# A change to a kernel

A Trainium2 kernel in raw Bass. Each change is traced through the code before it is run; then its result is given, and at the end why.

## The inputs

From the reference program:

~~~python
D_MODEL = 1024
BATCH = 1
SEQ = 256
DEPTH = 2
N_BRANCH = 4
HEAD_DIM = 64
BRANCH_WIDTH = D_MODEL // N_BRANCH
N_HEADS = BRANCH_WIDTH // HEAD_DIM
NORM_EPS = 1e-6
RW_DECAY_LORA = 64
RW_AAA_LORA = 64
RW_GATE_LORA = 128
RW_DECAY_SCALE = 0.606531
RW_LN_EPS = 64e-5
SB_BLOCK = 128
RET_CHUNK = 128
RET_GN_EPS = 1e-5
ROPE_BASE = 10000.0
CONV_WIDTH = 31
CONV_LN_EPS = 1e-5
D_FF = 2816
N_EXPERTS = 8
TOP_K = 2
D_FF_EXPERT = 1408
MOE_BLOCK = 256
RW_IN = 3 * BRANCH_WIDTH + RW_DECAY_LORA + RW_AAA_LORA + RW_GATE_LORA
SB_IN = 3 * BRANCH_WIDTH
RET_IN = 4 * BRANCH_WIDTH
CONV_IN = 2 * BRANCH_WIDTH
N_IN = RW_IN + SB_IN + RET_IN + CONV_IN
MIX_SPLITS = [RW_IN, RW_IN + SB_IN, RW_IN + SB_IN + RET_IN]
RW_SPLITS = [BRANCH_WIDTH, 2 * BRANCH_WIDTH, 3 * BRANCH_WIDTH,
             3 * BRANCH_WIDTH + RW_DECAY_LORA, 3 * BRANCH_WIDTH + RW_DECAY_LORA + RW_AAA_LORA]
RMS_EPS = 1e-6
ROPE_THETA = 500000.0
SSD_HEAD_DIM = 64
SSD_D_INNER = D_MODEL
SSD_GROUPS = 4
def setup_inputs(seed=0):
    out = dict(first_inputs(seed))
    for name, value in second_inputs(seed + 1).items():
        if name != "x":
            out[name + "_2"] = value
    return out
def setup_inputs(seed=0):
    import zlib
    import numpy as np
    out = dict(_drawn_inputs(seed))
    spreads = {}
    factors = {'rw_k_k': 3.319,
     'rw_ln_b': 8.0,
     'sb_q_norm': 2.706,
     'conv_b': 6.321,
     'conv_ln_b': 8.0,
     'even_conv_b_2': 6.727,
     'even_q_norm_2': 8.0,
     'even_k_norm_2': 8.0,
     'odd_norm_w_2': 6.285,
     'odd_q_norm_2': 8.0,
     'odd_k_norm_2': 8.0}
    for name, (base, spread) in spreads.items():
        noise = np.random.default_rng([zlib.crc32(name.encode()), seed]).standard_normal(out[name].shape)
        drawn = base * np.exp(spread * noise) if base else spread * noise
        out[name] = jnp.asarray(drawn.astype(out[name].dtype))
    for name, factor in factors.items():
        out[name] = (out[name] * factor).astype(out[name].dtype)
    return out
~~~

## The kernel

This version passes the check below. Parts that the changes do not touch are left out, as marked.

~~~python
import concourse.bass as bass
from concourse import mybir
from contextlib import ExitStack
from collections import namedtuple
import numpy as np
F = mybir.dt.float32
U32 = mybir.dt.uint32
I32 = mybir.dt.int32
R = mybir.dt.float32r
ALU = mybir.AluOpType
ACT = mybir.ActivationFunctionType
AX = mybir.AxisListType
T = 256
# ... lines 14 to 18 left out
RAW = 6
# ... lines 20 to 53 left out
    for key, half, width in (("pr", 32, 64), ("pp", 8, 16)):
# ... lines 55 to 70 left out
    put("cp", np.tile(c, (2, 1)))
    put("sp", np.tile(s, (2, 1)))
    put("cpe", np.tile(c[:, PLACE], (2, 1)))
    put("spe", np.tile(s[:, PLACE], (2, 1)))
# ... lines 75 to 127 left out
MUL, ADD, SUB, MAX, MIN = ALU.mult, ALU.add, ALU.subtract, ALU.max, ALU.min
# ... lines 129 to 131 left out
    for piece in loads(w)[0]:
# ... lines 133 to 143 left out
SETS = (2, 2, 2, 1, 1, 1, 1, 1)
DENSE = 2
GROUPS = ((2,), (3, 4), (5, 6), (7,))
CHUNKS = ((0, 512), (512, 512), (1024, 384))
HALVES = (slice(0, 64), slice(64, 128))
def loads(w):
    out, at = [], {}
    def piece(name, j, src):
        at[name, j] = len(out)
        out.append(Load(src, src.shape[0] // 128, src.shape[1], None, sum(z.turn is None for z in out)))
    def expert_piece(name, j, W, r0, r1, c0, c1, turn):
        at[name, j] = len(out)
        out.append(Load(W[:, r0:r1, c0:c1], (r1 - r0) // 128, c1 - c0, turn, sum(z.turn == turn for z in out)))
    def cols(name, W, c0, c1):
        for j, c in enumerate(range(c0, c1, 256)):
            piece(name, j, W[:, c:min(c + 256, c1)])
    def mix(l):
        W = w["w_in"][l]
# ... lines 162 to 172 left out
    def up(name, w1, w3, j, nt):
        for k, W in ((1, w1), (3, w3)):
            piece(f"{name}.{k}", j, W[:, 256 * j:min(256 * j + 256, 128 * nt)])
# ... lines 176 to 184 left out
    def expert_up(p, ch):
        c0, width = CHUNKS[ch]
# ... lines 187 to 190 left out
        for half in range(2):
# ... lines 192 to 203 left out
    W = w["even_w_in_2"][0]
    cols("exbc", W, 1024, 3072)
# ... lines 206 to 213 stand in the diff
    cols("oqk", W, 0, 2048)
    cols("ov", W, 2048, 3072)
    cols("og", W, 3072, 4096)
    for k in range(4):
        piece("oo.2", k, w["odd_w_out_2"][0][256 * k:256 * k + 256, :])
# ... lines 219 to 222 left out
    def up(self, engine, *name):
        self.count[engine] += 1
        if name:
            assert name not in self.table, name
            self.table[name] = engine, self.count[engine]
        return self.sems[engine], 1
    def on(self, *name):
        engine, value = ("PE", 1) if self.known is None else self.known[name]
        return self.sems[engine], value
    def now(self, engine):
        return self.sems[engine], self.count[engine]
class Rehearsal:
    def then_inc(self, sem, n):
        return self
    def wait_ge(self, sem, n):
        return self
# ... lines 239 to 242 left out
def build(nc, w, shapes, cst, par, xT, outT):
    ctx = ExitStack()
    with ctx:
# ... lines 246 to 264 left out
        LOADS, li = loads({k: np.broadcast_to(np.float32(0), n) for k, n in shapes.items()})
# ... lines 266 to 268 left out
        v_in = [sem(f"placed_values_landed{i}") for i in range(2)]
        warm, first_half, c0_in, par_in, c1_in, c2_in, lora_in, out_done, expert_half = (
            sem(k) for k in ("warm_zeros", "first_half_landed", "c0_landed", "par_landed", "c1_landed", "c2_landed", "lora_landed", "out_landed", "expert_half_landed"))
        sems = {"PE": sem("tensor_done"), "V": sem("vector_done"), "A": sem("scalar_done"), "G": sem("gpsimd_done")}
        counts = [Counts(sems)]
        def up(engine, *name):
            return counts[0].up(engine, *name)
        def on(*name):
            return counts[0].on(*name)
        def now(engine):
            return counts[0].now(engine)
# ... lines 280 to 296 left out
        def c(k, p=128, p0=0):
            g, o, n = where[k]
            return CT[g][p0:p0 + p, o:o + n]
        def pc(k, j=0, p0=0, p1=128):
            o, n = poff[k]
            return P_[p0:p1, o + j:o + j + 1]
# ... lines 303 to 308 left out
        ident = c("id")
# ... lines 310 to 317 left out
        def mm(e, out, l, r, start):
            return e.matmul(out, l, r, start=start, stop=True, skip_group_check=True)
# ... lines 320 to 328 left out
        def stt(e, out, a, s, b, o0, o1):
            return e.scalar_tensor_tensor(out=out, in0=a, scalar=s, in1=b, op0=o0, op1=o1)
        def ts(e, out, a, s1, s2, o0, o1=None):
            return e.tensor_scalar(out, a, s1, None, o0) if o1 is None else e.tensor_scalar(out, a, s1, s2, o0, o1)
        def tanh2(e, out, x, bias=0.0):
            return e.activation(out, x, ACT.Tanh, bias=bias, scale=0.5)
        def copy(e, out, x, scale=1.0):
            return e.activation(out, x, ACT.Copy, scale=scale)
# ... lines 337 to 343 left out
            e.tensor_tensor(a, a, x, MUL).then_inc(*up("V"))
# ... lines 345 to 349 left out
            e.tensor_tensor(a, a, x, MUL).then_inc(*up("V"))
# ... lines 351 to 354 left out
        def sums(e, cols_, tiles):
# ... lines 356 to 359 left out
        def spread(e, b, rs, js):
            for q, j in enumerate(js):
                for i in range(2):
                    for h in range(2):
                        last = mm(e, b[64 * h:64 * h + 64, T * q + 128 * i:T * q + 128 * i + 128],
                                  rs[:, i, j, h:h + 1].broadcast_to([128, 64]), ident, True)
            return last
# ... lines 367 to 395 left out
        def round_part(e, i, q):
            z, to = in_halves(i, q, (parts_of(i)[0], raw_of(i)))
            copy(e, to[0], to[1]).then_inc(*up("A", z % "hi", i))
        def pool_free(e):
            if now("G")[1]:
                e.wait_ge(*now("G"))
        odd_late = [li["og", 2], li["og", 3]] + [li["oo.2", j] for j in range(4)]
        even_late = [li["eg", 0], li["eg", 1]] + [li["eo.2", j] for j in range(6)]
        pool_pieces = {li["xd", (p, half, 2)] for p in range(8) for half in range(2)} | set([] + odd_late)
        def rest_piece(e, i, engine):
            if engine == "G":
                pool_free(e)
            for q in range(2 if i in HALVED else 1):
                rest_part(e, i, q, engine)
# ... lines 410 to 434 left out
        def token(e, i, blk, b):
            wv, n = wts(i), LOADS[i].n
            if blk == 0:
                e.wait_ge(*on("lo", i))
            for k in range(8):
                last = mm3(e, b[:, 0:n], cut(H, lambda z: z[:, k, 128 * blk:128 * blk + 128]), cut(wv, lambda z: z[:, k, :]), k == 0)
            last.then_inc(*(up("PE", "used", i) if blk else up("PE", "half", i)))
# ... lines 442 to 453 left out
            e.tensor_tensor(SQ[:, 0:2, :], SQ[:, 0:2, :], SQ[:, 2 * j:2 * j + 2, :], ADD).then_inc(*up("V", "joined", n, j))
# ... lines 455 to 477 left out
        def begin_pe(e, n, pieces, between=None):
# ... lines 479 to 534 left out
            e.tensor_tensor(H[1][:, k:k + 2, :], tmp[:, k:k + 2, :], H[0][:, k:k + 2, :].bitcast(F), SUB).then_inc(*up("V", "H lo", n, k))
# ... lines 536 to 551 left out
        ar = Arena(0)
# ... lines 553 to 555 left out
        own = ar.at
# ... lines 557 to 566 left out
        Gm, Ym, AR = rw(2, 4, 256), rw(2, 4, 64), rw(2, 4, 2, 64)
# ... lines 568 to 604 left out
        def bulk_pe(e, l):
            def one(name, j, u):
# ... lines 607 to 611 left out
                column_tile(e, p, bank_of(u), H, 1).then_inc(*up("PE", "used", p))
# ... lines 613 to 728 left out
                e.tensor_tensor(BP[i][1], BV[i], BP[i][0].bitcast(F), SUB).then_inc(*up("V", "branch lo", l, i))
# ... lines 730 to 759 left out
                e.tensor_tensor(Mo, Mo, v, ADD).then_inc(*up("V", "merged", l, n))
# ... lines 761 to 798 left out
        def stick_dve(e, l):
# ... lines 800 to 816 left out
            for h in range(4):
                u, w_ = s_u[h % 2], s_w[h % 2]
# ... lines 819 to 830 left out
        def stick_act(e, l):
# ... lines 832 to 836 left out
            for h in range(4):
                u, w_ = s_u[h % 2], s_w[h % 2]
# ... lines 839 to 916 left out
            e.tensor_tensor(d, y, y, MUL).then_inc(*up("V", "heads squares", *key))
# ... lines 918 to 925 left out
            e.tensor_tensor(y, y, two(b), MUL).then_inc(*up("V"))
# ... lines 927 to 934 left out
            e.tensor_tensor(c_up[:, :, 30:286], acc, d, MUL).then_inc(*up("V"))
# ... lines 936 to 940 left out
                    e.wait_ge(sems["V"], now("V")[1] - 1)
# ... lines 942 to 948 left out
            e.tensor_tensor(d, acc, acc, MUL).then_inc(*up("V", "conv squares", l))
# ... lines 950 to 957 left out
            e.tensor_tensor(acc, acc, b[:, 0:T].unsqueeze(1).broadcast_to([128, 2, T]), MUL).then_inc(*up("V"))
# ... lines 959 to 974 left out
                e.tensor_tensor(s_, r_tm, r_t2, ADD).then_inc(*up("V", "rotated", l, i))
# ... lines 976 to 982 left out
                e.tensor_tensor(u[:, 0:256], b2[:, 0:256], dk, MUL).then_inc(*up("V"))
                e.tensor_tensor(u[:, 256:384], b2[:, 256:384], dk[:, 0:128], MUL).then_inc(*up("V", "ret masked", l, h))
# ... lines 985 to 1020 left out
        def rwkv_pe(e, l):
# ... lines 1022 to 1098 left out
            for q in range(4):
                o, j = 64 * (q % 2), q // 2
                hs = slice(o, o + 64)
                W, U = rtmp[hs, 0, :], rtmp[hs, 1, :]
# ... lines 1103 to 1135 left out
        def rwkv_act(e, l):
# ... lines 1137 to 1176 left out
            for q in range(4):
                hs = HALVES[q % 2]
                W, U = rtmp[hs, 0, :], rtmp[hs, 1, :]
# ... lines 1180 to 1192 left out
        def rwkv_dve(e, l):
# ... lines 1194 to 1199 left out
            e.tensor_tensor(rd[:, 6:8, :], pz[:, 6:8, 0:T], pz[:, 6:8, 1:T + 1], SUB).then_inc(*up("V"))
# ... lines 1201 to 1206 left out
            e.tensor_tensor(rd[:, 0:6, :], pz[:, 0:6, 0:T], pz[:, 0:6, 1:T + 1], SUB).then_inc(*up("V"))
# ... lines 1208 to 1226 left out
            e.tensor_tensor(rtmp, kk, kk, MUL).then_inc(*up("V", "kk squares", l))
            e.wait_ge(*on("Pi", l))
            e.tensor_tensor(cum, cum, sig, SUB).then_inc(*up("V", "decay before", l))
# ... lines 1230 to 1239 left out
            e.tensor_tensor(k, k, rtmp, MUL).then_inc(*up("V"))
# ... lines 1241 to 1243 left out
            e.tensor_tensor(kk, kk, two(b6), MUL).then_inc(*up("V"))
            e.wait_ge(*now("V"))
            e.tensor_tensor(be, kk, aa, MUL).then_inc(*up("V"))
            e.wait_ge(*now("V"))
            e.tensor_tensor(be, be, Pi, MUL).then_inc(*up("V", "beta", l))
            e.tensor_tensor(ka, k, Pi, MUL).then_inc(*up("V", "kappa", l))
# ... lines 1250 to 1254 left out
                e.tensor_tensor(AR[:, i, :, 0, :], ch(kk)[:, i], ch(Pm)[:, i], MUL).then_inc(*up("V"))
                e.tensor_tensor(AR[:, i, :, 1, :], ch(r)[:, i], ch(Pp)[:, i], MUL).then_inc(*up("V", "AR", l, i))
            yield
            e.wait_ge(*on("bonus sums", l))
            e.tensor_tensor(bon, two(b7), v, MUL).then_inc(*up("V", "bon", l))
# ... lines 1260 to 1272 left out
                    e.tensor_copy(Ym8[HALVES[q]], eye).then_inc(*up("V"))
                    e.tensor_copy(Xm[HALVES[q]], eye).then_inc(*(up("V", "eye", l) if q else up("V")))
# ... lines 1275 to 1281 left out
                    e.tensor_tensor(Am, m3(Gm)[:, :, 0:64], msk, MUL).then_inc(*up("V", "level mask", l, lv + 1))
                e.wait_ge(*on("X product", l, lv))
                e.tensor_tensor(Xm, Xm, eight(bx), SUB).then_inc(*up("V"))
                e.wait_ge(*on("Y product", l, lv))
                e.tensor_tensor(Ym8, Ym8, eight(by), SUB).then_inc(*up("V", "Y", l, lv))
                yield
            for q in range(4):
                hs = HALVES[q % 2]
                W = rtmp[hs, 0, :]
# ... lines 1291 to 1293 left out
                    e.tensor_tensor(W, W, b6[hs, 0:256], SUB).then_inc(*up("V", "W", l, q))
# ... lines 1295 to 1300 left out
                        e.tensor_tensor(St, St, ps, ADD).then_inc(*up("V"))
# ... lines 1302 to 1312 left out
            e.tensor_tensor(cum, cum, bon, ADD).then_inc(*up("V"))
            e.wait_ge(*now("V"))
            e.tensor_tensor(cum, cum, gg, MUL).then_inc(*up("V", "branch", l, 0))
# ... lines 1316 to 1325 left out
            e.tensor_tensor(Am, m3(Gm)[:, :, 0:64], msk, MUL).then_inc(*up("G", "level mask", l, 0))
# ... lines 1327 to 1495 left out
        def down_pe(e, name, part, j, nt, first, banks=B[4:8]):
# ... lines 1497 to 1560 left out
            e.tensor_tensor(hid[1][:, 2 * j:2 * j + m, :], v, hid[0][:, 2 * j:2 * j + m, :].bitcast(F), SUB).then_inc(*up("V", "hid lo", name, j))
        def add_X(e, n, j, value, ready):
            e.wait_ge(*ready)
            e.tensor_tensor(X[:, 2 * j:2 * j + 2, :], X[:, 2 * j:2 * j + 2, :], value, ADD).then_inc(*up("V", "added", n, j))
# ... lines 1565 to 1623 left out
        GROUP_OF = {p: g for g, ps in enumerate(GROUPS) for p in ps}
# ... lines 1625 to 1723 left out
            e.tensor_copy(m_lg, B[5][:, 0:16].rearrange("p (i e) -> p i e", i=2)).then_inc(*up("V"))
# ... lines 1725 to 1731 left out
            e.tensor_copy(m_fx, m_idx).then_inc(*up("V"))
# ... lines 1733 to 1737 left out
            e.tensor_tensor(m_sel, m_s1, m_s2, ADD).then_inc(*up("V", "selected"))
# ... lines 1739 to 1741 left out
            e.tensor_tensor(m_gs[:, :, 0:1], m_mx[:, :, 1:2], m_mx[:, :, 0:1], SUB).then_inc(*up("V"))
            e.wait_ge(*now("V"))
            e.tensor_tensor(m_gs[:, :, 0:1], m_gs[:, :, 0:1], rt2[1][:, 0:2].unsqueeze(2), MUL).then_inc(*up("V", "logit gap"))
# ... lines 1745 to 1753 left out
            e.tensor_copy(m_who, m_int.bitcast(U32)).then_inc(*up("V"))
            e.wait_ge(*on("ranks"))
            e.tensor_tensor(m_v, B[5][:, 16:32].rearrange("p (i e) -> p i e", i=2), m_sel, MUL).then_inc(*up("V"))
# ... lines 1757 to 1784 left out
        def places_dve(e, g):
# ... lines 1786 to 1789 left out
            for blk in range(2):
                for n, p in enumerate(GROUPS[g]):
                    w_ = 128 * SETS[p]
# ... lines 1793 to 1854 left out
        def turn_hidden_dve(e, p, ch, s, b):
            m = CHUNKS[ch][1] // 128
            e.wait_ge(*on("hid hi", p, ch, s))
            if (p, s) in PACKED:
                part = m_hid[s][0][:, 4 * ch:4 * ch + m, :]
# ... lines 1860 to 1877 left out
        def expert_up_pe(e, p, ch, k, h):
            i = li["xu", (p, ch, k, h)]
            wv, width, g = wts(i), CHUNKS[ch][1], GROUP_OF[p]
# ... lines 1881 to 2039 left out
        def moe_act(e):
# ... lines 2041 to 2045 left out
            for p in range(9):
                jobs = turn_jobs(p)
                for i in range(STEPS):
                    piece = turn_piece(p, i)
                    if piece is not None:
# ... lines 2051 to 2058 left out
                        elif piece[0] == "xu":
                            _, ch, k, h = piece[1]
                            for s in range(SETS[p] if h else 0):
                                t, width = unit[p, ch, s], CHUNKS[ch][1]
# ... lines 2063 to 2100 left out
        def packed_dve(e, p, ch, k, s):
            t, width = unit[p, ch, s], CHUNKS[ch][1]
# ... lines 2103 to 2117 left out
        def moe_dve(e):
# ... lines 2119 to 2123 left out
            for p in range(9):
# ... lines 2125 to 2127 left out
                for i in range(STEPS):
                    piece = turn_piece(p, i)
                    if piece is not None:
# ... lines 2131 to 2137 left out
                        elif piece[0] == "xu":
                            _, ch, k, h = piece[1]
                            for s in range(SETS[p] if h else 0):
                                t, width = unit[p, ch, s], CHUNKS[ch][1]
# ... lines 2142 to 2178 left out
        def qk_evac(e, i, u, b, raw, sq, f0, placed):
            rounds(e, i)
            e.wait_ge(*on("used", i))
            for q in range(2):
# ... lines 2183 to 2185 left out
                copy(e, dst, src).then_inc(*(up("A", "raw", i) if q else up("A")))
            if u >= 2:
                e.wait_ge(*on("head sums", i - 2))
            e.wait_ge(*on("raw", i))
            e.activation(sq[u % 2], raw[:, f0:f0 + 2, :], ACT.Square).then_inc(*up("A", "out", i))
        def qk_sums(e, i, n, f0, sq):
# ... lines 2192 to 2195 left out
            last.then_inc(*up("PE", "head sums", i))
        def qk_factors(e, i, n, name):
            r, x, a = (z[:, 0:4 * n] for z in (rt_[1], rt_[0], rt_[2]))
            e.wait_ge(*on("head sums", i))
            ts(e, x, B[7][:, 0:4 * n], 1.0 / 64, EPS, MUL, ADD).then_inc(*up("V"))
# ... lines 2201 to 2204 left out
            ts(e, rv_[:, :, 0:n // 2, :], rv_[:, :, 0:n // 2, :], -0.125, None, MUL).then_inc(*up("V", "factors", name))
        def turn_pe(e, name, tiles, banks2, tmps, n):
            r = factor_view(rt_, n)
            e.wait_ge(*on("factors", name))
            for s in range(len(tiles) + 1):
                if s:
                    e.wait_ge(*on("unturned", name, s - 1))
# ... lines 2212 to 2258 stand in the diff
                    case = cases[t]
                    for a in case.after:
                        e.wait_ge(*on(*a))
                    if t >= 3:
                        e.wait_ge(*on("attended", name, t - 3))
                    if t >= 2:
                        e.wait_ge(*on("weights by key", name, t - 2, 1))
                    for at, n, qs, keys, _, _ in case.parts:
                        for hh in range(2):
                            last = mm(e, case.banks[hh][:, at:at + n], qs(hh), keys(hh), True)
                    last.then_inc(*up("PE", "scores", name, t))
# ... lines 2270 to 2289 stand in the diff
                    last.then_inc(*up("PE", "values", name, t - 2))
                yield
        def attend_dve(e, name, cases, z):
            for t in range(len(cases) + 2):
                if t < len(cases):
                    case, m = cases[t], z.m[t % 2]
                    e.wait_ge(*on("scores", name, t))
                    for hh in range(2):
                        v = z.v[t % 2][hh]
                        if t >= 2:
                            e.wait_ge(*on("weights turned", name, t - 2, hh))
                        for at, n, _, _, f_, mask in case.parts:
                            stt(e, v[:, at:at + n], case.banks[hh][:, at:at + n], f_(hh), mask, MUL, ADD).then_inc(*up("V"))
                        e.wait_ge(*now("V"))
                        for k, (at, n) in enumerate(case.sums):
                            last = e.tensor_reduce(m[:, 0, hh, k:k + 1], v[:, at:at + n], AX.X, MIN)
# ... lines 2306 to 2317 stand in the diff
                if t < len(cases):
                    m = z.m[t % 2]
                    for hh in range(2):
                        e.wait_ge(*on("weights", name, t, hh))
                        e.reciprocal(m[:, 2, hh, :], m[:, 1, hh, :]).then_inc(*up("V", "one over sum", name, t, hh))
                    yield
        def last_rest(e, name, cases):
# ... lines 2325 to 2330 left out
        def attend_act(e, name, cases, z):
            for t in range(len(cases) + 2):
                if t < len(cases):
                    case, m = cases[t], z.m[t % 2]
                    for hh in range(2):
                        v = z.v[t % 2][hh]
                        e.wait_ge(*on("top", name, t, hh))
                        for k, (at, n) in enumerate(case.sums):
                            last = exp(e, v[:, at:at + n], v[:, at:at + n], scale=-1.0, bias=m[:, 0, hh, k:k + 1], accum_out=m[:, 1, hh, k:k + 1])
                            last.then_inc(*(up("A", "weights", name, t, hh) if k == len(case.sums) - 1 else up("A")))
                if 1 <= t <= len(cases):
                    n = 128 * len(cases[t - 1].blocks)
                    if t >= 3:
                        e.wait_ge(*on("values", name, t - 3))
                    for hh in range(2):
                        e.wait_ge(*on("weights turned", name, t - 1, hh))
# ... lines 2347 to 2359 stand in the diff
                    copy(e, hi, whole).then_inc(*up("A", "hid hi", name, j))
                yield
        def out_pe(e, name, part, nt, banks):
            for j in range(nt // 2):
                down_pe(e, name, part, j, nt, j == 0, banks)
# ... lines 2365 to 2386 left out
        e_tmps = [tuple(ea(T) for _ in range(3)) for _ in range(2)]
        gt_at = ea.at
        e_gt = ea(2, T)
        e_vn = [ea(2, T), e_gt]
# ... lines 2391 to 2400 left out
        e_tiles = []
        for hp in range(4):
            e_tiles += [(4 * g + hp, "eqn", False) for g in range(3)] + [(12 + 4 * g + hp, "ekn", True) for g in range(3)]
        e_tmps = [e_tmps[s % 2] for s in range(len(e_tiles))]
# ... lines 2405 to 2407 left out
        def even_case(hp, i):
            own = slice(128 * i, 128 * i + 128)
            def part(g, at, n, ks, mask):
                return (at, n, lambda hh: e_raw[HALVES[hh], 4 * g + hp, own], lambda hh: e_raw[HALVES[hh], 12 + 4 * g + hp, ks],
                        lambda hh: e_rs[:, i, 4 * g + hp, hh:hh + 1], mask)
            def val(g, blk):
                return lambda hh: e_v[:, blk, 64 * (8 * g + 2 * hp + hh):64 * (8 * g + 2 * hp + hh) + 64]
            placed = lambda z: z[:, hp, :].rearrange("p (m a) -> p a m", a=4)[:, 2 * i:2 * i + 2, :]
            after = [("turned", "even", 6 * hp + 5)]
            u = 2 * hp + i
# ... lines 2418 to 2424 stand in the diff
                         part(2, 384, 128, own, dm[:, 640:768])],
                        [(0, 512)], [0] * 4, [(val(0, 0), 0, 128, 0), (val(0, 1), 128, 128, 0), (val(1, i), 256, 128, 0), (val(2, i), 384, 128, 0)],
# ... lines 2427 to 2430 left out
        def y_act(e):
            for j in range(4):
# ... lines 2433 to 2438 stand in the diff
            for j in range(4):
                e.wait_ge(*on("hid hi", "eo", j))
# ... lines 2441 to 2464 stand in the diff
                column_tile(e, p, b, H, 0)
                yield
                column_tile(e, p, b, H, 1).then_inc(*up("PE", "used", p))
                if name == "eqk" and j:
                    qk_sums(e, p - 1, 24, 2 * j - 2, e_sq[(j - 1) % 2])
                yield
# ... lines 2471 to 2485 stand in the diff
                    rounds(e, p)
                yield
                if name == "eqk":
                    qk_evac(e, p, j, b, e_raw, e_sq, 2 * j, True)
                else:
                    silu_act(e, p, b, e_gt2)
# ... lines 2492 to 2498 stand in the diff
            rests(e, p)
# ... lines 2500 to 2509 stand in the diff
                yield
                if name == "eqk":
                    rests(e, p)
                    yield
                    if j == 11:
                        qk_factors(e, p, 24, "even")
# ... lines 2516 to 2518 left out
        def ssd_pe(e):
            def group_sums(g):
# ... lines 2521 to 2524 left out
                last.then_inc(*up("PE", "ssd sums", g))
# ... lines 2526 to 2530 left out
            last.then_inc(*up("PE", "dt turned"))
# ... lines 2532 to 2623 left out
        def ssd_dve(e):
# ... lines 2625 to 2637 left out
            for h in range(17):
                g = h // 4
                if h < 16:
                    u, b = e_u[h % 2], B[(1, 0)[h % 2]]
                    if h % 4 == 0:
                        if h:
                            e.wait_ge(*on("ssd weights", h - 1))
# ... lines 2645 to 2650 left out
                    ts(e, u[:, 0:256], b[:, 0:256], tokd[:, 1, 0, h:h + 1], 0.0, SUB, MIN).then_inc(*up("V"))
                    ts(e, u[:, 256:384], b[:, 128:256], tokd[:, 1, 1, h:h + 1], 0.0, SUB, MIN).then_inc(*up("V", "decay gap", h))
                    e.wait_ge(*on("decay", h))
                    e.wait_ge(*on("CB masked", g))
                    e.tensor_tensor(u, u, cbm, MUL).then_inc(*up("V", "ssd weights", h))
                if h >= 2 and h % 2 == 0:
                    f = h // 2 - 1
                    e.wait_ge(*on("ssd product", h - 1))
                    stt(e, xbc[:, f, :], xbc[:, f, :], pc("eds", f), B[2][:, 0:T], MUL, ADD).then_inc(*up("V", "ssd out", f))
# ... lines 2660 to 2664 left out
            e.wait_ge(*on("ssd sums", 3))
            ts(e, x, B[3][:, 0:8], 1.0 / 256, EPS, MUL, ADD).then_inc(*up("V"))
# ... lines 2667 to 2669 left out
            e.wait_ge(*on("ssd wide"))
            for f in range(8):
# ... lines 2672 to 2681 stand in the diff
            for u in range(3, 13):
                name, j = CONV[u]
# ... lines 2684 to 2694 left out
        def even_act(e):
# ... lines 2696 to 2700 left out
            for u in range(14):
                if u < 13:
# ... lines 2703 to 2706 left out
                    e.wait_ge(*on("used", p))
# ... lines 2708 to 2737 left out
        def even_dve(e):
# ... lines 2739 to 2752 left out
            for u in range(13):
# ... lines 2754 to 2775 left out
                else:
                    e.wait_ge(*on("silu", p))
                    stt(e, zs[:, 2 * j:2 * j + 2, :], e_gt, 1.0, two(B[u % 8]), ADD, MUL).then_inc(*up("V", "out", p))
                    if j == 0:
                        ts(e, dtT, dtT, pc("edt", 0, 0, 16), None, ADD).then_inc(*up("V", "dt biased"))
                    if j == 2:
                        step_sizes_dve(e)
            e.wait_ge(c2_in, 16)
            e.tensor_copy(one_hot, ident[0:16, 0:16]).then_inc(*up("V"))
# ... lines 2785 to 2799 left out
        def even_pool(e):
            e.wait_ge(*on(*x_done(4, 3)))
            for z in e_pad:
# ... lines 2803 to 2810 stand in the diff
        o_sq = [o_oT[:, 0:2, :], o_oT[:, 2:4, :]]
        o_tmps = [tuple(oa(T) for _ in range(3)) for _ in range(2)]
# ... lines 2813 to 2817 left out
        o_tiles = []
        for hp in range(8):
            o_tiles += [(hp, "oqn", False), (8 + hp, "okn", True)]
        o_tmps = [o_tmps[s % 2] for s in range(len(o_tiles))]
        def odd_case(hp):
            ca = c("ca")
            def part(i, at, mask):
# ... lines 2825 to 2829 left out
            after = [("turned", "odd", 2 * hp + 1)]
            if hp == 2:
                after.append(("out", li["ov", 3], 0))
            return Case(after, ((B[0], B[2], B[4])[hp % 3], (B[1], B[3])[hp % 2]),
                        [part(0, 0, ca[:, 128:256]), part(1, 128, ca)], [(0, 128), (128, 256)], [0, 1, 1],
                        [(val(0), 0, 256, 0), (val(1), 256, 128, 128)], o_oT[:, hp, :], o_g[:, hp, :],
                        (hp // 2, o_oThi[:, f2, :], (o_oT[:, f2, :], o_oTlo[:, f2, :])) if hp % 2 else None)
# ... lines 2837 to 2843 stand in the diff
        def odd_free(u):
            name, j = ODDP[u - 1 if ODDP[u][0] == "og" else u - 4 if u in (4, 5) else u - 2]
            return ("out", li[name, j], 1 if ODDP[u][0] == "og" else u % 2) if name == "ov" else ("out", li[name, j])
        def oddp_pe(e):
            for u, (name, j) in enumerate(ODDP[3:], 3):
# ... lines 2849 to 2860 left out
                else:
# ... lines 2862 to 2864 left out
                    column_tile(e, p, b, H, 1).then_inc(*up("PE", "used", p))
# ... lines 2866 to 2913 left out
        def odd_act(e):
# ... lines 2915 to 2920 left out
            for j in range(3):
                e.wait_ge(*on("raw", li["oqk", j]))
                if j == 2:
                    e.wait_ge(*on("head sums", li["oqk", 0]))
                e.activation(o_sq[j % 2], o_raw[:, 2 * j:2 * j + 2, :], ACT.Square).then_inc(*up("A", "out", li["oqk", j]))
            walk(ODD, reciprocals=True, bulk=oddp_act(e), A=attend_act(e, "oo", o_cases, o_z), O=out_act(e, "oo", 8))
        def odd_dve(e):
# ... lines 2928 to 2932 left out
            for j in range(3):
                widened(e, 5, li["oqk", j], o_raw[:, 2 * j:2 * j + 2, :], B[4 + j]).then_inc(*up("V", "raw", li["oqk", j]))
            walk(ODD, reciprocals=True, bulk=oddp_dve(e), Q=turn_dve(e, "odd", o_tiles, (B[6], B[7]), o_tmps, o_raw),
                 A=attend_dve(e, "oo", o_cases, o_z), L=last_rest(e, "oo", o_cases), O=out_dve(e, "oo", 8))
# ... lines 2937 to 2944 stand in the diff
            ffn_pe(e)
            mix_pe(e, 1)
# ... lines 2947 to 2967 left out
            even_pool(e)
            odd_pool(e)
# ... lines 2970 to 2980 stand in the diff
            for j in (2, 3):
                e.dma_start(X[:, 2 * j:2 * j + 2, :], x_quarter(j)).then_inc(x_in[j], 16)
            e.dma_start(raw_of(0)[:, 1024:2048], fixed_w[0][:, 1024:2048]).then_inc(landed[0], 16)
            who = {}
            for i, piece in enumerate(LOADS):
                if i == 0:
                    continue
                if piece.turn is not None and piece.turn not in who:
                    e.wait_ge(*on("experts known"))
                    who[piece.turn] = e.value_load(m_int[0:1, piece.turn:piece.turn + 1], min_val=0, max_val=7)
                if i == 2:
# ... lines 2992 to 2997 stand in the diff
                    if i - RAW == li[f"rw{l}", 0]:
                        e.wait_ge(*on("lora pad", l))
# ... lines 3000 to 3008 stand in the diff
                else:
                    src = expert_w[bass.ds(who[piece.turn], 1), piece.place].rearrange("x p n -> p (x n)")
                if i == FIRST:
                    e.dma_start(raw[:, 0:1024], src[:, 0:1024]).then_inc(expert_half, 16)
                    e.dma_start(raw[:, 1024:2048], src[:, 1024:2048]).then_inc(landed[i % RAW], 16)
                    continue
                e.dma_start(raw, src[:, 0:piece.kt * piece.n]).then_inc(landed[i % RAW], 16)
# ... lines 3016 to 3047 left out
~~~

## The check

Each version is built for the chip and then run in the instruction-level simulator with its race detector on. The run must end, and the outputs must be finite and agree with the reference within bounds. A version can fail by a data race, a semaphore race, a deadlock, NaN or inf, wrong values, a read of memory that it has not written, or a refusal by the build. The simulator fills memory that was never written with NaN and refuses most reads of bytes that still belong to an earlier tile.

## Change 1, to the kernel above

~~~diff
--- before.py
+++ after.py
@@ -206,8 +206,12 @@
     cols("edt", W, 3072, 3200)
     cols("ez", W, 0, 1024)
     cols("eqk", W, 3088, 6160)
-    cols("ev", W, 6160, 7696)
-    cols("eg", W, 7696, 8208)
+    for j in (0, 2, 4):
+        piece("ev", j, W[:, 6160 + 256 * j:6416 + 256 * j])
+    piece("eg", 0, W[:, 7696:7952])
+    for j in (1, 3, 5):
+        piece("ev", j, W[:, 6160 + 256 * j:6416 + 256 * j])
+    piece("eg", 1, W[:, 7952:8208])
     for k in range(6):
         piece("eo.2", k, w["even_w_out_2"][0][256 * k:256 * k + 256, :])
     W = w["odd_w_in_2"][0]
@@ -2212,47 +2216,39 @@
                 if s < len(tiles) and tiles[s][2]:
                     spread(e, banks2[0], r, [tiles[s][0]]).then_inc(*up("PE", "key factors", name, s))
                 if s:
-                    if s >= 2:
-                        e.wait_ge(*on("sin part", name, s - 2))
-                    mm(e, banks2[1][:, 0:T], c("pp"), tmps[s - 1][2], True).then_inc(*up("PE", "turn", name, s - 1))
+                    if s >= 3:
+                        e.wait_ge(*on("turned", name, s - 3))
+                    at = T * ((s - 1) % 2)
+                    mm(e, banks2[1][:, at:at + T], c("pp"), tmps[s - 1][2], True).then_inc(*up("PE", "turn", name, s - 1))
                 yield
         def turn_dve(e, name, tiles, banks2, tmps, raw):
+            cos, sin = {"even": (c("cpe"), c("spe")), "odd": (c("cp"), c("sp"))}[name]
             for s in range(len(tiles) + 1):
                 if s < len(tiles):
                     j, key, is_k = tiles[s]
-                    un = tmps[s][2]
+                    own, un, across = tmps[s]
                     if s >= 2:
-                        e.wait_ge(*on("turn", name, s - 2))
-                        e.wait_ge(*on("cos part", name, s - 2))
+                        e.wait_ge(*on("turned", name, s - 2))
                     if is_k:
                         e.wait_ge(*on("key factors", name, s))
-                        stt(e, un, raw[:, j, :], pc(key), banks2[0][:, 0:T], MUL, MUL).then_inc(*up("V", "unturned", name, s))
+                        stt(e, un, raw[:, j, :], pc(key), banks2[0][:, 0:T], MUL, MUL).then_inc(*up("V"))
+                        e.wait_ge(*now("V"))
+                        e.tensor_tensor(across, un, sin, MUL).then_inc(*up("V", "unturned", name, s))
+                        e.tensor_tensor(own, un, cos, MUL).then_inc(*up("V", "own part", name, s))
                     else:
-                        ts(e, un, raw[:, j, :], pc(key), None, MUL).then_inc(*up("V", "unturned", name, s))
+                        stt(e, across, raw[:, j, :], pc(key), sin, MUL, MUL).then_inc(*up("V", "unturned", name, s))
+                        stt(e, own, raw[:, j, :], pc(key), cos, MUL, MUL).then_inc(*up("V", "own part", name, s))
                 if s:
-                    tmp, tm2, un = tmps[s - 1]
                     e.wait_ge(*on("turn", name, s - 1))
-                    e.tensor_tensor(tm2, banks2[1][:, 0:T], c({"even": "spe", "odd": "sp"}[name]), MUL).then_inc(*up("V", "sin part", name, s - 1))
-                    e.wait_ge(*on("cos part", name, s - 1))
-                    e.wait_ge(*now("V"))
-                    e.tensor_tensor(raw[:, tiles[s - 1][0], :], tmp, tm2, ADD).then_inc(*up("V", "turned", name, s - 1))
-                yield
-        def turn_pool(e, name, tiles, tmps, pieces={}):
-            for s in range(len(tiles) + 1):
-                if s:
-                    tmp, tm2, un = tmps[s - 1]
-                    if s >= 3:
-                        e.wait_ge(*on("turned", name, s - 3))
-                    e.wait_ge(*on("unturned", name, s - 1))
-                    pool_free(e)
-                    e.tensor_tensor(tmp, un, c({"even": "cpe", "odd": "cp"}[name]), MUL).then_inc(*up("G", "cos part", name, s - 1))
-                if s in pieces:
-                    rest_piece(e, pieces[s], "G")
+                    e.wait_ge(*on("own part", name, s - 1))
+                    at = T * ((s - 1) % 2)
+                    e.tensor_tensor(raw[:, tiles[s - 1][0], :], banks2[1][:, at:at + T], tmps[s - 1][0], ADD).then_inc(*up("V", "turned", name, s - 1))
+                yield
         Case = namedtuple("Case", "after banks parts sums blocks vals out gate part")
-        Buffers = namedtuple("Buffers", "v t d m")
+        Buffers = namedtuple("Buffers", "v t m")
         def attend_buffers(ar, n, groups):
             return Buffers([[ar(n) for _ in range(2)] for _ in range(2)], [[ar(n) for _ in range(2)] for _ in range(2)],
-                           [[[ar(128) for _ in range(groups)] for _ in range(2)] for _ in range(2)], [ar(3, 2, groups) for _ in range(2)])
+                           [ar(3, 2, groups) for _ in range(2)])
         def attend_pe(e, name, cases, z):
             for t in range(len(cases) + 2):
                 if t < len(cases):
@@ -2270,20 +2266,24 @@
                 if 1 <= t <= len(cases):
                     case = cases[t - 1]
                     for hh in range(2):
-                        e.wait_ge(*on("diagonal", name, t - 1, hh))
-                        for j, k in enumerate(case.blocks):
-                            last = mm(e, case.banks[hh][:, 128 * j:128 * j + 128], z.v[(t - 1) % 2][hh][:, 128 * j:128 * j + 128],
-                                      z.d[(t - 1) % 2][hh][k], True)
+                        e.wait_ge(*on("weights", name, t - 1, hh))
+                        for j in range(len(case.blocks)):
+                            last = e.transpose(case.banks[hh][:, 128 * j:128 * j + 128], z.v[(t - 1) % 2][hh][:, 128 * j:128 * j + 128], ident)
                         last.then_inc(*up("PE", "weights turned", name, t - 1, hh))
                 if t >= 2:
                     case = cases[t - 2]
-                    if name == "eo" and t == 2:
-                        for z_ in v_in:
-                            e.wait_ge(z_, 16 * 8 * 3)
+                    if name == "eo" and t in (2, 6):
+                        for k, z_ in enumerate(v_in):
+                            e.wait_ge(z_, 16 * 8 * (3 if t == 6 else 2 - k))
                     if name == "oo" and t == 2:
                         e.wait_ge(*on("out", li["ov", 3], 1))
                     for hh in range(2):
                         e.wait_ge(*on("weights by key", name, t - 2, hh))
+                        e.wait_ge(*on("one over sum", name, t - 2, hh))
+                    for k in range(len(case.sums)):
+                        for hh in range(2):
+                            mm(e, case.banks[0][HALVES[hh], 256 + 128 * k:384 + 128 * k],
+                               z.m[t % 2][:, 2, hh, k:k + 1].broadcast_to([128, 64]), ident, True)
                     for n, (val, at, w_, to) in enumerate(case.vals):
                         for hh in range(2):
                             last = mm(e, case.banks[0][HALVES[hh], to:to + w_], val(hh), z.t[t % 2][hh][:, at:at + w_], n == 0)
@@ -2306,12 +2306,15 @@
                             last.then_inc(*(up("V", "top", name, t, hh) if k == len(case.sums) - 1 else up("V")))
                 if t >= 2:
                     case = cases[t - 2]
-                    o = case.banks[0][:, 0:max(to + w_ for _, _, w_, to in case.vals)]
+                    width = 128 * len(case.sums)
+                    o, over = case.banks[0][:, 0:width], case.banks[0][:, 256:256 + width]
+                    if case.gate.shape != o.shape:
+                        o, over = (z_.rearrange("p (a m) -> p a m", a=2) for z_ in (o, over))
+                    e.wait_ge(*on("out", li["og", (t - 2) // 2] if name == "oo" else li["eg", (t - 2) // 4]))
                     e.wait_ge(*on("values", name, t - 2))
-                    if case.gate.shape != o.shape:
-                        o = o.rearrange("p (a m) -> p a m", a=2)
-                    e.wait_ge(*on("out", li["og", (t - 2) // 2] if name == "oo" else li["eg", (t - 2) // 4]))
-                    stt(e, case.out, o, 0.5, case.gate, MUL, MUL).then_inc(*up("V", "attended", name, t - 2))
+                    stt(e, case.gate, over, 0.5, case.gate, MUL, MUL).then_inc(*up("V"))
+                    e.wait_ge(*now("V"))
+                    e.tensor_tensor(case.out, o, case.gate, MUL).then_inc(*up("V", "attended", name, t - 2))
                 if t >= 3 and cases[t - 3].part is not None:
                     attend_rest(e, name, cases[t - 3])
                 yield
@@ -2347,13 +2350,6 @@
                         copy(e, z.t[(t - 1) % 2][hh][:, 0:n], cases[t - 1].banks[hh][:, 0:n]).then_inc(*up("A", "weights by key", name, t - 1, hh))
                 if t < len(cases):
                     yield
-                    for hh in range(2):
-                        e.wait_ge(*on("one over sum", name, t, hh))
-                        if t >= 2:
-                            e.wait_ge(*on("weights turned", name, t - 2, hh))
-                        for k in range(len(cases[t].sums)):
-                            last = copy(e, z.d[t % 2][hh][k], ident, scale=z.m[t % 2][:, 2, hh, k:k + 1])
-                            last.then_inc(*(up("A", "diagonal", name, t, hh) if k == len(cases[t].sums) - 1 else up("A")))
                 if t >= 2 and cases[t - 2].part is not None:
                     j, hi, (whole, _) = cases[t - 2].part
                     e.wait_ge(*on("attended", name, t - 2))
@@ -2418,7 +2414,7 @@
             if u == 0:
                 after.append(("y normed", 7))
             if u in (1, 2):
-                after.append(("out", li["ev", 3 + u], 2 - u))
+                after.append(("out", li["ev", 2 * u], 2 - u))
             f2 = slice(hp - 1, hp + 1)
             return Case(after, ((B[0], B[2], B[5])[u % 3], (B[1], B[4])[u % 2]),
                         [part(0, 0, 256, slice(0, 256), dm[:, 256 * i:256 * i + 256]), part(1, 256, 128, own, dm[:, 512:640]),
@@ -2433,6 +2429,9 @@
                 if j == 0:
                     e.wait_ge(*on("turned", "even", 23))
                     e.wait_ge(*on("y normed", 7))
+                if j == 3:
+                    for z_ in v_in:
+                        e.wait_ge(z_, 16 * 8 * 3)
                 copy(e, y_hi[:, 2 * j:2 * j + 2, :], xbc[:, 2 * j:2 * j + 2, :]).then_inc(*up("A", "hid hi", "eo", j))
                 yield
         def y_dve(e):
@@ -2441,24 +2440,24 @@
                 e.tensor_tensor(y_lo[:, 2 * j:2 * j + 2, :], xbc[:, 2 * j:2 * j + 2, :], y_hi[:, 2 * j:2 * j + 2, :].bitcast(F), SUB).then_inc(
                     *up("V", "hid lo", "eo", j))
                 yield
-        DIL = [("eqk", j) for j in range(12)] + [("ev", j) for j in range(6) for _ in range(2)] + [("eg", j) for j in range(2)]
+        V_ORDER = (0, 2, 4, 1, 3, 5)
+        DIL = ([("eqk", j, 0) for j in range(12)] + [("ev", j, i) for j in V_ORDER[:3] for i in range(2)] + [("eg", 0, 0)]
+               + [("ev", j, i) for j in V_ORDER[3:] for i in range(2)] + [("eg", 1, 0)])
         CONV = [("exbc", j) for j in range(8)] + [("edt", 0)] + [("ez", j) for j in range(4)]
-        LATE = 24
+        LATE = 18
         def dil_bank(u):
             return B[6] if u >= LATE else B[4 + u % 3]
         def dil_free(u):
             v = max(v for v in range(u) if dil_bank(v) is dil_bank(u))
-            name, j = DIL[v]
-            if name == "ev":
-                return ("out", li[name, j], v % 2)
-            return ("out", li[name, j])
+            name, j, i = DIL[v]
+            return ("out", li[name, j], i) if name == "ev" else ("out", li[name, j])
         def dil_pe(e):
-            for u, (name, j) in enumerate(DIL):
+            for u, (name, j, i) in enumerate(DIL):
                 p, b = li[name, j], dil_bank(u)
                 if u >= 3:
                     e.wait_ge(*on(*dil_free(u)))
                 if name == "ev":
-                    token(e, p, u % 2, b)
+                    token(e, p, i, b)
                     yield
                     continue
                 e.wait_ge(*on("lo", p))
@@ -2471,15 +2470,16 @@
                 if name == "eqk" and j == 11:
                     qk_sums(e, p, 24, 22, e_sq[1])
         def dil_act(e):
-            for u, (name, j) in enumerate(DIL):
+            for u, (name, j, i) in enumerate(DIL):
                 p, b = li[name, j], dil_bank(u)
                 if name == "ev":
-                    if u % 2 == 0:
+                    n = V_ORDER.index(j)
+                    if i == 0:
                         rounds(e, p)
-                    e.wait_ge(*on("half" if u % 2 == 0 else "used", p))
-                    if j >= 2 and u % 2 == 0:
-                        e.wait_ge(v_in[j % 2], 16 * 8 * (j // 2))
-                    copy(e, e_vn[j % 2][:, u % 2, :], b[:, 0:256]).then_inc(*up("A", "out", p, u % 2))
+                    e.wait_ge(*on("used" if i else "half", p))
+                    if n >= 2 and i == 0:
+                        e.wait_ge(v_in[n % 2], 16 * 8 * (n // 2))
+                    copy(e, e_vn[n % 2][:, i, :], b[:, 0:256]).then_inc(*up("A", "out", p, i))
                     yield
                     continue
                 if name == "eg":
@@ -2492,7 +2492,9 @@
                 yield
         def silu_act(e, p, b, tmp):
             e.wait_ge(*on("used", p))
-            if p - 1 in (li["eg", 0], li["og", 0], li["og", 1], li["og", 2]):
+            if p == li["eg", 1]:
+                e.wait_ge(*on("out", li["eg", 0]))
+            if p - 1 in (li["og", 0], li["og", 1], li["og", 2]):
                 e.wait_ge(*on("out", p - 1))
             tanh2(e, tmp, two(b)).then_inc(*up("A", "silu", p))
         def silu_dve(e, p, b, tmp, dst):
@@ -2500,10 +2502,10 @@
             e.wait_ge(*on("silu", p))
             stt(e, dst, tmp, 1.0, two(b), ADD, MUL).then_inc(*up("V", "out", p))
         def dil_dve(e):
-            for u, (name, j) in enumerate(DIL):
+            for u, (name, j, i) in enumerate(DIL):
                 p, b = li[name, j], dil_bank(u)
                 if name == "ev":
-                    if u % 2:
+                    if i:
                         rests(e, p)
                     yield
                     continue
@@ -2672,10 +2674,11 @@
                 g = f // 2
                 stt(e, y[:, f, :], y[:, f, :], pc("esn", f), B[1 + g // 2][:, T * (g % 2):T * (g % 2) + T], MUL, MUL).then_inc(*up("V", "y normed", f))
             yield
-        EVEN = "." + ".D" * 25 + "Q" + ".Q" * 12 + "AQR.AQR." + "AQRQ" * 2 + "AQRQQ" * 2 + "ARYARYOYAOYALOOOO"
+        EVEN = "." + ".D" * 25 + "Q" + ".QQ" * 3 + "." + "AQR.Q.QAQR.Q.QAQR.QQ" + "AQR.Q.QAQR.QQAQR.QQ" + "ARY.ARYOYAOYALOOOO"
         assert EVEN.count(".") == 40
         def even_out_pe(e):
             e.wait_ge(*on("attended", "eo", 5))
+            e.wait_ge(*on("out", li["eg", 1]))
             yield from out_pe(e, "eo", even_part, 12, e_out)
         def even_pe(e):
             begin_pe(e, 4, [(li["exbc", j], B[j]) for j in range(3)], lambda: last_scatters_pe(e))
@@ -2803,8 +2806,6 @@
                 pool_free(e)
                 last = e.memset(z[:, :, 0:3], 0.0)
                 last.then_inc(*(up("G", "tap pads") if z is e_pad[1] else up("G")))
-            e.wait_ge(c2_in, 16)
-            turn_pool(e, "even", e_tiles, e_tmps)
         oa = Arena(0)
         o_raw = oa(16, T)
         o_v, o_g, (o_oT, o_oTlo) = oa(2, 1024), oa(8, T), in_place(oa, 8, T)
@@ -2837,7 +2838,7 @@
         o_cases = [odd_case(hp) for hp in range(8)]
         odd_part = lambda k: (o_oThi[:, k, :], o_oTlo[:, k, :])
         ODDP = [("oqk", j) for j in range(8)] + [("ov", j) for j in range(4) for _ in range(2)] + [("og", j) for j in range(4)]
-        ODD = "." * 10 + ".QQ.Q.QQ.AR.QQ.AR...." + "AQRQ." * 5 + "AR." + "AOALOOO"
+        ODD = "." * 10 + ".Q.Q.QAR.Q.QAR.Q.QQ.Q.QQ.Q" + "AR.Q" * 5 + "AR." + "AOALOOO"
         assert ODD.count(".") == 26
         def odd_bank(u):
             return B[5] if ODDP[u][0] == "og" else B[6] if u == 2 else B[1] if u == 3 else B[4 + u % 2]
@@ -2937,8 +2938,7 @@
             for j in range(4):
                 add_X(e, 6, j, two(B[4 + j]), filled("oo", j))
         def odd_pool(e):
-            turn_pool(e, "odd", o_tiles, o_tmps, {9: odd_late[0], 11: odd_late[1], 15: odd_late[2]})
-            for p in odd_late[3:]:
+            for p in odd_late:
                 rest_piece(e, p, "G")
         def tensor_program(e):
             mix_pe(e, 0)
@@ -2970,11 +2970,12 @@
         def x_quarter(j):
             return xT[:, 2 * j:2 * j + 2, :]
         def place_values(e, j):
+            n = V_ORDER.index(j)
             e.wait_ge(*on("out", li["ev", j], 1))
             for a in range(4):
                 for h in range(2):
                     p0 = 64 * (a % 2) + 32 * h
-                    e.dma_start(e_v[p0:p0 + 32, a // 2, 256 * j:256 * j + 256], e_vn[j % 2][a:128:4, h, :]).then_inc(v_in[j % 2], 16)
+                    e.dma_start(e_v[p0:p0 + 32, a // 2, 256 * j:256 * j + 256], e_vn[n % 2][a:128:4, h, :]).then_inc(v_in[n % 2], 16)
         def sync_program(e):
             e.dma_start(P_[:, :], par).then_inc(par_in, 16)
             e.dma_start(raw_of(0)[:, 0:1024], fixed_w[0][:, 0:1024]).then_inc(first_half, 16)
@@ -2992,6 +2993,9 @@
                     e.dma_start(CT["c0"][:, :], cst["c0"]).then_inc(c0_in, 16)
                 if i == 4:
                     e.dma_start(CT["c1"][:, :], cst["c1"]).then_inc(c1_in, 16)
+                for j in V_ORDER:
+                    if i - RAW - 1 == li["ev", j]:
+                        place_values(e, j)
                 if i >= RAW:
                     e.wait_ge(*on("used", i - RAW))
                 for l in range(2):
@@ -3000,9 +3004,6 @@
                         e.dma_start(lw[0:64, :], w["rw_w2"][l]).then_inc(lora_in, 16)
                         e.dma_start(lam[64:128, :], w["rw_a2"][l]).then_inc(lora_in, 16)
                         e.dma_start(lg, w["rw_g2"][l]).then_inc(lora_in, 16)
-                j = i - RAW - li["ev", 0] - 1
-                if 0 <= j < 6:
-                    place_values(e, j)
                 raw = raw_of(i)
                 if piece.turn is None:
                     src = fixed_w[piece.place]
~~~

### Trace

1. Hunks in order.
- `loads`: pieces become ev0, ev2, ev4, eg0, ev1, ev3, ev5, eg1.
- `turn_pe`/`turn_dve`: sin is applied before the permutation, cos moves to Vector, `banks2[1]` is used in two halves, and `turn_pool` goes.
- `Buffers`: `d` goes.
- `attend_pe`: plain transposes, split `v_in` waits, and 1/sum spread into `banks[0]` columns 256 and up.
- `attend_dve`: the gate is scaled in place, then multiplied.
- `attend_act`: the diagonal copies go.
- `even_case`: a new `after`.
- `y_act`: a `v_in` wait at j == 3.
- `DIL` becomes triples, with `LATE` = 18.
- `dil_*` and `silu_act` follow the new order.
- `EVEN`, `even_out_pe`, both pool programs and `ODD` change.
- `place_values` and the sync loop use `V_ORDER`.

2. Load order. With b = `li["ev",0]`, the indices are ev2 = b+1, ev4 = b+2, eg0 = b+3, ev1 = b+4, ev3 = b+5, ev5 = b+6, eg1 = b+7. The column ranges 6160+256j and 7696/7952 match the old ones. `DIL` walks pieces in the same index order, so the ring order holds.

3. Value placement. Each `place_values` adds 8 × 16 = 128. `v_in[0]` takes n = 0, 2, 4 and `v_in[1]` takes n = 1, 3, 5. Case 0 waits 256 and 128, covering ev0, ev2 and ev4. Columns 64*(8g+2hp+hh) for hp 0 and 1 lie in j = 0, 2, 4, and case 4 waits 384 on both. Can n = 4 increments meet the 256 wait? ACT waits `v_in[0]` ≥ 256 before it writes n = 4's source, so they come later. The sync loop places ev j at i = li+7, after waits only on pieces already used. ACT's n = 5 wait needs ev1 placed at i = b+11, which needs used b+4 at most. No cycle there.

4. Dilated banks. The u indices are: eqk 0..11, ev0 12,13, ev2 14,15, ev4 16,17, eg0 18, ev1/ev3/ev5 19..24, eg1 25. The last early use of B[4] is u = 15 = (ev2, 1), and of B[5] it is u = 16 = (ev4, 0). `("out", li["ev", 2 * u], 2 - u)` gives (ev2, 1) for case 1 and (ev4, 0) for case 2, so both agree. `dil_free(18)` is (ev4, 1), and `dil_free(19)` is eg0's output.

5. Turn values. Old: (P·un)·sin. New: P·(un·sin). These agree if sin is equal on the paired rows. The construction of `s` and `pp` is left out, so this stays open. Buffers: tile s reuses parity s-2 after `turned s-2`, which follows `turn s-2`, so `across` and `own` are free. `un` has a wait between its write and its reads. Vector waits `c2_in` in `even_dve` before these reads.

6. `banks2[1]` halves. Turn s-1 writes half (s-1)%2 after `unturned s-1` and `turned s-3`. Vector issues `turned s-2`, reading the other half, after `unturned s-1`. With T = 256, two fp32 halves are 2048 bytes, one bank. So a Tensor write and a Vector read of one bank can overlap, with nothing ordering them. The Trainium skill's PSUM page counts this as a collision even at disjoint columns. Whether it happens depends on timing, as `own part` sits in between on Vector. It is a possible fault.

7. Attention arithmetic. `over` for query block k is `z.m[:, 2, hh, k]` broadcast as lhsT against `ident`, giving [64, 128] with 1/sum along columns. For odd, columns 256..511; for even, 256..383. Of those columns, 256..383 held turned weights, already copied per `weights by key`. `over` finishes on the same queue before values start at column 0, so clearing the bits does no harm. `z.m[t % 2]` column 2 is rewritten by the reciprocal of case t, after `attended t-2`, which waits `values t-2`. The gate product has a `now("V")` wait before its read. Only one tensor input per Vector instruction is in PSUM.

8. ODD. Dots: 10 + 10 + 5 + 1 = 26. Q: 12 + 5 = 17, for 16 tiles plus one. Case hp needs Q number 2hp+3: A0 has 3, A1 has 5, A2 has 12, A6 has 16, A7 has 17. Gates: og k takes dots 19+2k and 20+2k. A2 follows dot 20, A4 dot 22, A6 dot 24, A8 dot 26. Each gate is issued before the Vector step that waits on it.

9. EVEN, Q side. Dots are 26 + 3 + 1 + 5 + 4 + 1 = 40. Q count is 1 + 6 + 9 + 9 = 25. Case 0 needs the 7th Q and has 7. Case 2 needs the 13th and has 13, case 4 the 19th and has 19, case 6 the 25th and has 25.

10. EVEN, gate side. The bulk takes two dots per eqk piece (24), one per token half (12) and two per eg (4). So eg0 is dots 31,32, ev1/ev3/ev5 are 33..38, and eg1 is 39,40. Positions: A0 after dot 30, A1 after 32, A2 after 34, A3 after 35, A4 after 37, A5 after 38, A6 after 39, then `RY`, dot 40, A7. In `attend_dve` at t = 2 the wait is eg index 0//4 = 0, closed by dot 32. At t = 6 it is `li["eg", (6 - 2) // 4]` = eg1, before `attended 4` and inside A6.

11. Which dot issues eg1's output on Vector? In `dil_dve`, the ev branch ends in `yield` / `continue`. The non-ev path then meets a bare `yield` before anything else, and only afterwards `if name == "eqk":`. Dot 39 therefore issues nothing for eg1. The else branch (three lines left out, evidently `silu_dve` and a yield) can run only at dot 40. `silu_dve` holds the `up("V", "out", p)`.

12. So at A6 the Vector queue has a wait for eg1's "out", while the increment is a later instruction on that same queue. Can another engine raise it? No: the increment is `up("V", ...)`. ScalarE's `silu` for eg1 cannot help, since Vector never reaches its reader. PE's dot 40 may run, then PE starves for `attended`. In the old string every dot preceded A2, so this wait was always met. The body of `walk` is left out; letters in order per engine is how the 40/25/10/8 counts fit the generators.

13. Pool. `odd_pool` now runs the rests without turns. `rest_part`'s waits are left out. Nothing printed waits on the removed "cos part" or "diagonal".

14. Weighing. The Vector self-wait at the seventh even attention step occurs on every schedule, as one dot of eg1 stands after A6. The half-bank overlap in step 6 is met earlier but depends on timing, and it ranks second. The forecast is a deadlock: Vector waits for eg1's gate, which its own later instruction would produce.

Verdict before the run: it deadlocks (chance of passing: 10 in 100).

### Result

The version failed with a data race.

~~~text
PsumBankConflict: PSUM bank conflict (core 0): DVE READ(b7) and the earlier PE WRITE(b7) both use PSUM bank 7, partitions 0-31, and nothing orders them: the earlier instruction is PE instruction #11174 and engine DVE is only synchronized with PE instructions through #11173.
Prior Instruction I-12345 :  PE Matmult wait:S[vector_done]>=1478 out=[dt.float32@b7_set+256:[[512, 128], [1, 256]]] in=[dt.float32@s_arena_set+22721:[[24072, 128], [1, 256]], dt.float32@s_c1_set:[[3328, 128], [1, 128]]] start_tensor_calc=True stop_tensor_calc=True tile_size=(128, 128) tile_position=(0, 0)  update:S[tensor_done]++1
Current Instruction I-17692 : DVE TensorTensor wait:S[vector_done]>=1477 out=[dt.float32@s_arena_set+10177:[[24072, 128], [1, 256]]] in=[dt.float32@b7_set:[[512, 128], [1, 256]], dt.float32@s_arena_set+21441:[[24072, 128], [1, 256]]] op=AluOpType.add  update:S[vector_done]++1
~~~

## Trying a fix

Step 6 found it: PE #11174 writes b7+256 after vector_done 1478, `turned s-3`, while DVE reads b7's other half after 1477, `own part s-2`. A turn must wait for `turned s-2`. Step 12's eg1 wait is mended too: `EVEN` needs dot 40 before A6.

~~~diff
--- before.py
+++ after.py
@@ -2217,6 +2217,6 @@
                     spread(e, banks2[0], r, [tiles[s][0]]).then_inc(*up("PE", "key factors", name, s))
                 if s:
-                    if s >= 3:
-                        e.wait_ge(*on("turned", name, s - 3))
+                    if s >= 2:
+                        e.wait_ge(*on("turned", name, s - 2))
                     at = T * ((s - 1) % 2)
                     mm(e, banks2[1][:, at:at + T], c("pp"), tmps[s - 1][2], True).then_inc(*up("PE", "turn", name, s - 1))
@@ -2675,5 +2675,5 @@
                 stt(e, y[:, f, :], y[:, f, :], pc("esn", f), B[1 + g // 2][:, T * (g % 2):T * (g % 2) + T], MUL, MUL).then_inc(*up("V", "y normed", f))
             yield
-        EVEN = "." + ".D" * 25 + "Q" + ".QQ" * 3 + "." + "AQR.Q.QAQR.Q.QAQR.QQ" + "AQR.Q.QAQR.QQAQR.QQ" + "ARY.ARYOYAOYALOOOO"
+        EVEN = "." + ".D" * 25 + "Q" + ".QQ" * 3 + "." + "AQR.Q.QAQR.Q.QAQR.QQ" + "AQR.Q.QAQR.QQAQR.QQ." + "ARYARYOYAOYALOOOO"
         assert EVEN.count(".") == 40
         def even_out_pe(e):
~~~

Each turn now follows the Vector read of the previous one, so no two engines meet in b7. Vector issues `turned s-2` after `unturned s-1`, needing only turn s-2, so no cycle arises, for even or odd. `EVEN` keeps 40 dots, and eg1's output precedes its wait. Left-out `walk`, the weight rests behind the moved dot and the sign layout of `pp` remain the risks. Chance of passing: 77 in 100.

The patched version passed the check.

The pass confirms that ordering turn s-1 behind `turned s-2` cures the race; it was not run on a chip. The overlap of that matmul with Vector's add is given up. The moved dot was not run alone. The reading of 1478 as `turned s-3` is likely false: at the first pair s is 2, below "if s >= 3", so it is `unturned 1`. "needing only turn s-2" omits `own part s-2`.

## Why change 1 failed

The deciding rule stands in the Trainium skill's PSUM page: two engines must be kept apart by bank and quadrant, not by address. Before the change, `sin part s-2`, Vector's read of the previous turn, held back the next write.

A chip would be harmed if the accesses overlap: the page measures `PSUM_COLLISION` and wrong read data for this pair, disjoint columns included.

The second rule, not shown by a run: a queue cannot pass a wait whose increment stands later on that same queue.

The trace in hindsight. Step 6 found the fault, then undervalued it: "Whether it happens depends on timing, as `own part` sits in between on Vector." Between `unturned s-1` and the add there is no wait that holds Tensor's matmul back, so the pair is unordered on every schedule. The race detector tests order, not overlap in time.

Step 14 therefore ranked by the wrong measure. The unordered pair arises at the first Q steps of `EVEN`, long before A6, and the check stops there.

Steps 9 to 12 recount the printed string correctly: thirty dots before A0, the fortieth after A6, while A6 needs eg1's output. That deadlock was not run. The patched version moves the fortieth dot before A6, so its pass does not show whether the old order would have hung.

Step 5's open question about sin on paired rows was harmless: the patched version keeps the same arithmetic and passed.

To carry over. When a change splits one PSUM bank by columns, on the same partitions, to double-buffer between two engines, look for a wait or a chain of waits that orders each write against the other engine's access to the other half, one way or the other. If none exists, treat it as a certain race in this check.
